# A change to a kernel

A Trainium2 kernel in raw Bass. Each change is traced through the code before it is run; then its result is given, and at the end why.

## The inputs

From the reference program:

~~~python
D_MODEL = 2048
BATCH = 1
SEQ = 256
DEPTH = 1
N_MEM = 256
NORM_EPS = 1e-6
SSD_WIDTH = D_MODEL // 2
SSD_HEAD_DIM = 64
SSD_HEADS = SSD_WIDTH // SSD_HEAD_DIM
SSD_GROUPS = 2
SSD_HEADS_PER_GROUP = SSD_HEADS // SSD_GROUPS
SSD_STATE = 128
SSD_CONV = 4
SSD_CHUNK = 128
SSD_CONV_DIM = SSD_WIDTH + 2 * SSD_GROUPS * SSD_STATE
SSD_IN = SSD_WIDTH + SSD_CONV_DIM + SSD_HEADS
RWKV_WIDTH = D_MODEL - SSD_WIDTH
RWKV_HEAD_DIM = 64
RWKV_HEADS = RWKV_WIDTH // RWKV_HEAD_DIM
RWKV_DECAY_RANK = 96
RWKV_AAA_RANK = 96
RWKV_GATE_RANK = 256
RWKV_IN = 3 * RWKV_WIDTH + RWKV_DECAY_RANK + RWKV_AAA_RANK + RWKV_GATE_RANK
RWKV_LN_EPS = 64e-5
MIX_WIDTH = SSD_WIDTH + RWKV_WIDTH
D_IN = SSD_IN + RWKV_IN
XATTN_HEADS = 4
XATTN_HEAD_DIM = D_MODEL // XATTN_HEADS
D_FF = 4 * D_MODEL
GRID_W = 64
CTX_LEN = 256
D_MIX = D_MODEL
HEAD_DIM = 128
NA_WIDTH = D_MIX // 2
NA_HEADS = NA_WIDTH // HEAD_DIM
NA_KH = 8
NA_KW = 16
FN_WIDTH = D_MIX // 4
FN_GROUPS = 4
HY_ORDER = 2
HY_BANDS = 16
def setup_inputs(seed=0):
    out = dict(first_inputs(seed))
    for name, value in second_inputs(seed + 1).items():
        if name != "x":
            out[name + "_2"] = value
    return out
def setup_inputs(seed=0):
    import zlib
    import numpy as np
    out = dict(_drawn_inputs(seed))
    spreads = {}
    factors = {'norm_mix_g': 2.709,
     'ssd_conv_b': 6.753,
     'ssd_norm_g': 4.999,
     'rwkv_w2': 7.308,
     'rwkv_a0': 4.184,
     'rwkv_k_k': 4.581,
     'rwkv_k_a': 3.123,
     'rwkv_ln_w': 8.0,
     'rwkv_ln_b': 8.0,
     'norm_x_g': 8.0,
     'norm_mem_g': 8.0,
     'norm_ffn_g': 3.398,
     'final_norm_g': 2.852,
     'norm1_g_2': 8.0,
     'norm2_g_2': 21.844,
     'na_rpb_2': 64.0,
     'hy_conv_b_2': 40.078,
     'hy_b1_2': 7.274,
     'hy_b2_2': 8.0,
     'hy_freq_2': 8.0,
     'hy_bias_2': 8.0,
     'mix_norm_g_2': 35.392,
     'ffn_conv_b_2': 24.304,
     'final_norm_g_2': 20.679}
    for name, (base, spread) in spreads.items():
        noise = np.random.default_rng([zlib.crc32(name.encode()), seed]).standard_normal(out[name].shape)
        drawn = base * np.exp(spread * noise) if base else spread * noise
        out[name] = jnp.asarray(drawn.astype(out[name].dtype))
    for name, factor in factors.items():
        out[name] = (out[name] * factor).astype(out[name].dtype)
    return out
~~~

## The kernel

This version passes the check below. Parts that the changes do not touch are left out, as marked.

~~~python
from contextlib import ExitStack
from itertools import accumulate, islice
import concourse.bass as bass
from concourse import mybir
F32 = mybir.dt.float32
F32R = mybir.dt.float32r
ACT = mybir.ActivationFunctionType
ALU = mybir.AluOpType
AX_X = mybir.AxisListType.X
ADD, SUB, MUL, MAX, MIN = ALU.add, ALU.subtract, ALU.mult, ALU.max, ALU.min
P = 128
T = 256
# ... lines 13 to 29 left out
COLS = [("norm_mix_g", 16), ("conv_w", 48), ("conv_b", 12), ("ssd_g", 8), ("ssd_d", 8), ("dt_bias", 1),
# ... lines 31 to 34 left out
        ("hy_b2", 1), ("hy_freq", 1), ("one", 1), ("eps6", 1), ("eps64", 1), ("zero", 1)]
MATS = ["ident", "ones", "bones"]
MATS1 = ["cm", "l1", "t1", "t2", "t4", "t8", "t16", "t32", "strict", "incl"]
def offsets(items):
    out, at = {}, 0
# ... lines 40 to 43 left out
class Count:
    def __init__(self, sem, by):
        self.sem, self.by, self.n, self.points, self.total = sem, by, 0, {}, 0
    def up(self, *points):
        self.n += self.by
        for point in points:
            self.points[point] = self.n
        return self.sem, self.by
    def at(self, *point):
        return self.sem, self.points.get(point[0] if len(point) == 1 else point, self.by)
    def now(self):
        return self.sem, self.n
    def end(self):
        return self.sem, max(self.total, self.by)
# ... lines 58 to 135 left out
def build(nc, A_, out):
    top = ExitStack()
    with top:
# ... lines 139 to 144 left out
        def scope(side="left"):
# ... lines 146 to 148 left out
        PSUM = top.enter_context(nc.psum_tensor("psum", [P, 8, 512], F32))
# ... lines 150 to 156 left out
        MT = new("mats", [P, len(MATS) * P])
# ... lines 158 to 161 left out
        ident, ones, bones = (MT[:, i * P:(i + 1) * P] for i in range(3))
# ... lines 163 to 194 left out
        rk, new = scope("right")
# ... lines 196 to 218 left out
        LD, CC, IC, KK, RT = (new(n, [P, 4, T]) for n in ("rld", "rc", "ric", "rkk", "rrt"))
        BT, KT, VT, AT = (new(n, [P, 2, 512]) for n in ("rbt", "rkt", "rvt", "rat"))
        LA, MB, MK, XI = (new(n, [P, 2, 512]) for n in ("rla", "rmb", "rmk", "rxt"))
# ... lines 222 to 228 left out
        SQR, RN, KM = (t[:, :, :].rearrange("p a n -> p (a n)").rearrange("p (j t) -> p j t", t=T) for t in (LA, MB, MK))
        B2, K2R = SQR, KM
        G2 = CC[:, :, :].rearrange("p a t -> p (a t)").rearrange("p (k n) -> p k n", k=2)
        M1C = M1[:, 0:len(MATS1) * P].rearrange("p (i t) -> p i t", t=P)
        mask = {n: M1C[:, i, 0:64] for i, n in enumerate(["eye"] + MATS1[1:])}
# ... lines 234 to 236 left out
        xt, new = scope("right")
        XT = new("xt", [P, 16, T])
        r0, new = scope("right")
# ... lines 240 to 254 left out
        r1, new = scope("right")
# ... lines 256 to 302 left out
        GP = new("gp", [P, 4, T + 2])
# ... lines 304 to 308 left out
        def col(name, j=0, rows=P):
            return PK[0:rows, off[name] + j:off[name] + j + 1]
# ... lines 311 to 316 left out
        fn, spt, ssd, mem, rw, mx = (Stage(count, n) for n in ("fnorm", "spec", "ssd", "mem", "rwkv", "mix"))
        res, xat, ctx, ff1, sn = (Stage(count, n) for n in ("res", "xattn", "ctx", "ffn1", "norm2"))
        inn, nat, hyn, fou, mgd, ff2 = (Stage(count, n) for n in ("inner", "na", "hyena", "fourier", "merged", "ffn2"))
# ... lines 320 to 323 left out
        d_xt, d_kx, d_cx, d_ms, d_df, d_fc, d_sp, d_out = (landing(n) for n in ("xt", "kx", "cx", "ms", "df", "fc", "sp", "out"))
# ... lines 325 to 330 left out
        def plan(name, w, k0, kt, spans, by, together=1):
            PL[name] = []
            for group in [spans[:together]] + [[span] for span in spans[together:]]:
                ck = min(CS // group[0][1], 4)
                ids = [[] for _ in group]
                for (c0, n), mine in zip(group, ids):
                    PL[name].append((len(blocks_made), c0, n, mine))
                    blocks_made.append(by)
                for k in range(0, kt, ck):
                    m = min(ck, kt - k)
                    for (c0, n), mine in zip(group, ids):
# ... lines 342 to 370 left out
        made(plan("xo", "xattn_wo", 0, 16, cols(0, 2048, 256), "v", 2))
# ... lines 372 to 394 left out
        def landed(e, i):
            e.wait_ge(w_in[i % NR].sem, 16 * (i // NR + 1))
# ... lines 397 to 481 left out
        def gemm_wide_p(e, blocks, X, need, carry=None, each_k=False):
            for i, bi, ci, g, n, k0, m, ids in in_order(blocks):
# ... lines 484 to 491 left out
                for j, kk in [(j, kk) for kk in range(m) for j in range(nt)] if singly else [(j, kk) for j in range(nt) for kk in range(m)]:
# ... lines 493 to 496 left out
                    e.matmul(both_of(g, j), w_hi[:, kk, s:s + 128], X[:, k, :], start=k == 0, stop=False, skip_group_check=True)
                    x = e.matmul(first_of(g, j), w_lo[:, kk, s:s + 128], X[:, k, 0:T], start=False, stop=last, skip_group_check=True)
# ... lines 499 to 559 left out
        def ada_first_v(e):
            e.wait_ge(*d_mt.at("all"))
            e.reduce_max(CB[:, :], ident.rearrange("p (c r) -> p r c", r=32)[:, 0:2, :], AX_X).then_inc(*ada.v.up("comb"))
# ... lines 563 to 660 left out
        def norm_a(e, s, src, tmp, rs, n_eps, H, gain=None, shift=None, need=None):
            if need:
                need(e)
            e.activation(tmp[:, 0:4, :], src[:, 0:4, :], ACT.Square).then_inc(*s.a.up(("sq", 0)))
            yield
            for g in range(1, 4):
                if g > 1:
                    e.wait_ge(*s.g.at("sum", g - 1))
                e.activation(tmp[:, 4:8, :], src[:, 4 * g:4 * g + 4, :], ACT.Square).then_inc(*s.a.up(("sq", g)))
# ... lines 670 to 724 left out
        def norm_v(e, s, src, tmp, rs, H, L, gain, shift, free=None, gains=None):
# ... lines 726 to 737 left out
            yield from normed_v(e, s, src, tmp, rs, H, L, gain, shift)
        def normed_v(e, s, src, tmp, rs, H, L, gain, shift):
# ... lines 740 to 743 left out
            for g in range(4):
# ... lines 745 to 747 left out
                if shift:
                    x = e.tensor_tensor(t, src[:, 4 * g:4 * g + 4, :], bc(rs, 1, [P, 4, T]), MUL)
                else:
                    for j in range(4):
                        x = e.scalar_tensor_tensor(t[:, j, :], src[:, 4 * g + j, :], gain(4 * g + j), rs, MUL, MUL)
# ... lines 753 to 760 left out
        def sums_a(e, s, src, tmp, rs, rc=None, weight=None):
            e.activation(tmp[:, 0:4, :], src[:, 0:4, :], ACT.Square).then_inc(*s.a.up(("sq", 0)))
            yield weight
            for g in range(1, 4):
                if g > 1:
                    e.wait_ge(*s.g.at("sum", g - 1))
                e.activation(tmp[:, 4:8, :], src[:, 4 * g:4 * g + 4, :], ACT.Square).then_inc(*s.a.up(("sq", g)))
# ... lines 768 to 871 left out
        def spectrum_v(e):
            d = [HD[:, i, :] for i in range(3)]
            yield
            for layer, bias in enumerate(("hy_b1", "hy_b2")):
                e.wait_ge(*spt.p.at("layer", layer))
                e.tensor_scalar(d[0], PSUM[0:64, 6 + layer, 0:T], col(bias, rows=64), col("hy_freq", rows=64), ADD,
# ... lines 878 to 887 left out
                e.tensor_scalar(d[0], d[0], 3.1415925, -3.1415925, MIN, MAX).then_inc(*spt.v.up(("turned", layer)))
# ... lines 889 to 902 left out
        def spectrum_a(e):
            d = [HD[:, i, :] for i in range(3)]
            yield
            for layer in range(2):
                e.wait_ge(*spt.v.at("turned", layer))
# ... lines 908 to 943 left out
        def ssd_v(e):
# ... lines 945 to 956 left out
            e.tensor_scalar(d[0], d[0], col("dt_bias", rows=16), None, ADD).then_inc(*ssd.v.up())
# ... lines 958 to 977 left out
            for c in range(2):
                e.wait_ge(*ssd.p.at("xt", c))
# ... lines 980 to 985 left out
            for c in range(2):
# ... lines 987 to 992 left out
                for b in range(4, 8):
                    h4 = slice(4 * b - 16, 4 * b - 12)
# ... lines 995 to 1039 left out
        def ssd_a(e):
# ... lines 1041 to 1045 left out
            e.activation(d[2][:, 0:1], col("a_log", rows=16), ACT.Exp)
# ... lines 1047 to 1050 left out
            e.activation(d[1], d[1], ACT.Ln, bias=col("one", rows=16)).then_inc(*ssd.a.up("ln"))
# ... lines 1052 to 1058 left out
            for c in range(2):
# ... lines 1060 to 1063 left out
                for b in range(4, 8):
                    h4 = slice(4 * b - 16, 4 * b - 12)
# ... lines 1066 to 1091 left out
        def ssd_p(e):
# ... lines 1093 to 1099 left out
            for c in range(2):
                e.transpose(PSUM[:, 4, 32 * c:32 * c + 16], d[0][:, 128 * c:128 * c + 128], ident[0:16, 0:16])
                x = e.transpose(PSUM[:, 4, 32 * c + 16:32 * c + 32], CSR[:, 128 * c:128 * c + 128], ident[0:16, 0:16])
            x.then_inc(*ssd.p.up("dtt"))
            e.wait_ge(*ssd.a.at("xs", 3))
            for c in range(2):
                for g in range(2):
                    sl = slice(3 + 128 * c, 131 + 128 * c)
# ... lines 1108 to 1110 left out
            for g in range(2):
                x = e.transpose(PSUM[:, 6, g * 128:g * 128 + 128], XB[:, 8 + g, 3:131], ident)
# ... lines 1113 to 1115 left out
            for c in range(2):
# ... lines 1117 to 1120 left out
                for j in range(8):
                    x = e.transpose(PSUM[:, 4 + 2 * c + j // 4, (j % 4) * 128:(j % 4) * 128 + 128],
                                    XB[:, j, 3 + 128 * c:131 + 128 * c], ident)
                x.then_inc(*ssd.p.up(("xt", c)))
# ... lines 1125 to 1161 left out
            for b in range(4, 8):
                for j in (2 * b - 8, 2 * b - 7):
                    for c in range(2):
                        x = e.transpose(PSUM[:, b, (j % 2) * T + 128 * c:(j % 2) * T + 128 * c + 128],
                                        YK[:, c, 128 * j:128 * j + 128], ident)
                x.then_inc(*ssd.p.up(("yt", b)))
            yield
            for g in range(2):
                yield
                e.wait_ge(*ssd.a.at("zsq", g))
                for i in range(4):
                    x = e.matmul(PSUM[:, 4 + g, 0:T], ones, ZZ[:, 4 * g + i, :], start=i == 0, stop=i == 3)
                x.then_inc(*ssd.p.up(("ss", g)))
                yield
        def row(j):
            return (j + 2) % 28
        def UU(a, b):
            return RK[:, row(a):row(a) + b - a, 1:T + 1]
        def U(j):
            return RK[:, row(j), 1:T + 1]
        def two(b):
            return PSUM[:, b:b + 2, :].rearrange("p b (j t) -> p (b j) t", t=T)
        def flat(t):
            return t.rearrange("p a t -> p (a t)")
        LEVELS = (2, 4, 8, 16, 32)
        def m8(n):
            return bc(mask[n], 1, [P, 8, 64])
        def m24(n):
            return bc(bc(mask[n], 1, [P, 4, 64]), 1, [P, 2, 4, 64])
        def by8(t):
            return t.rearrange("p (h t) -> p h t", t=64)
        def by24(t):
# ... lines 1194 to 1199 stand in the diff
                self.key, self.b0, self.b1 = (hf, tq), 4 + 2 * tq, 5 + 2 * tq
                self.LT, self.LV = flat(KK[:, :, :])[:, c], flat(IC[:, :, :])[:, c]
                self.X = flat(RK[:, row(8 + 4 * hf):row(8 + 4 * hf) + 4, :])[:, c]
                self.Z, self.ML, self.XT = X4[:, tq, :], X4[:, 2 + tq, :], XI[:, tq, :]
                self.LA, self.MB, self.MK = LA[:, tq, :], MB[:, tq, :], MK[:, tq, :]
                self.A, self.B, self.K, self.V = AT[:, tq, :], BT[:, tq, :], KT[:, tq, :], VT[:, tq, :]
                self.W, self.Q, self.G, self.C = self.Z, self.ML, self.X, self.A
        def load_w2(e, hf):
            c = slice(512 * hf, 512 * hf + 512)
            e.dma_start(BT[0:96, 0, :], A_["rw2"][:, c]).then_inc(*d_w2.up())
            e.dma_start(KT[0:96, 0, :], A_["ra2"][:, c]).then_inc(*d_w2.up(("half", hf)))
        def mixing_g(e):
            e.tensor_tensor(M1C[:, 1:10, 0:64], M1C[:, 1:10, 0:64], M1C[:, 1:10, 64:128], ADD).then_inc(*rw.g.up())
            e.tensor_tensor(M1C[:, 0, 0:64], ident[:, 0:64], ident[:, 64:128], ADD).then_inc(*rw.g.up("masks"))
            for n in range(14):
                e.wait_ge(*ev_v.at("rwkv", 2 * n + 1))
                if n > 2:
                    e.wait_ge(*rw.v.at("mix", n - 3))
                e.tensor_tensor(RING[n % 3], RK[:, row(2 * n):row(2 * n) + 2, 0:T], UU(2 * n, 2 * n + 2), SUB).then_inc(*rw.g.up(("shift", n)))
        def half_g(e, hf):
            c0, p0 = 512 * hf, 4 * hf
            rr, kq = UU(p0, p0 + 4), UU(8 + p0, 12 + p0)
            pce = bc(PCE[:, :, :], 3, [P, 4, 4, 64])
            yield
            yield 0.5
            yield
# ... lines 1226 to 1237 left out
            e.tensor_tensor(IC[:, :, :], IC[:, :, :], KK[:, :, :], MUL).then_inc(*rw.g.up(("ick", hf)))
            yield
            e.wait_ge(*rw.v.at("b", hf))
            e.tensor_tensor(B2.rearrange("p j (n t) -> p j n t", t=64), IC[:, :, :].rearrange("p j (n t) -> p j n t", t=64), pce,
                            MUL).then_inc(*rw.g.up(("b2", hf)))
            e.wait_ge(*rw.v.at("kt", hf))
            e.tensor_tensor(K2R.rearrange("p j (n t) -> p j n t", t=64), CC[:, :, :].rearrange("p j (n t) -> p j n t", t=64), pce,
# ... lines 1245 to 1249 left out
            e.wait_ge(*rw.p.at("mk", hf, 1))
            e.dma_start(G2, A_["rg2"].rearrange("(k p) n -> p k n", p=P)[:, :, c0:c0 + 512]).then_inc(*d_g2.up(("half", hf)))
# ... lines 1252 to 1257 left out
            if hf:
                e.wait_ge(*rw.p.at("s3", 1))
                e.dma_start(XT[:, :, :], A_["x"]).then_inc(*d_xt.up("all"))
            yield f"half{hf}"
        def pair_g(e, hf, tq):
# ... lines 1263 to 1267 left out
            e.tensor_tensor(by8(t.ML), by8(t.LT), m8("t2"), MUL).then_inc(*rw.g.up(("ml", *t.key, 2)))
# ... lines 1269 to 1271 left out
            for s in LEVELS:
                yield 0.5
                if s < 32:
                    e.wait_ge(*rw.p.at("z", *t.key, s))
                    e.tensor_tensor(by8(t.ML), by8(t.LT), m8(f"t{2 * s}"), MUL).then_inc(*rw.g.up(("ml", *t.key, 2 * s)))
                yield 0.5
            e.tensor_tensor(EP[:, tq, :].rearrange("p (j c) -> p j c", c=64), bc(mask["eye"], 1, [P, 4, 64]),
# ... lines 1279 to 1291 left out
        def half_v(e, hf):
# ... lines 1293 to 1299 left out
            e.tensor_scalar(LD[:, :, :], LD[:, :, :], -0.6065306597126334, None, MUL).then_inc(*rw.v.up())
            e.wait_ge(*rw.v.now())
            for j in range(4):
                x = e.tensor_tensor_scan(CC[:, j, :], rm64, LD[:, j, :], 0.0, MUL, ADD)
# ... lines 1304 to 1306 left out
            e.tensor_tensor(LD[:, :, :], CC[:, :, :], LD[:, :, :], SUB).then_inc(*rw.v.up(("cum", hf)))
# ... lines 1308 to 1313 left out
            e.tensor_copy(PCE[:, :, :], RT[:, :, 63::64]).then_inc(*rw.v.up(("pce", hf)))
            yield 0.5
            e.wait_ge(*rw.v.at("pce", hf))
            e.tensor_tensor(RT[:, :, :], RT[:, :, :], rr, MUL).then_inc(*rw.v.up(("rt", hf)))
# ... lines 1318 to 1327 left out
            e.scalar_tensor_tensor(LD[:, :, :], LD[:, :, :], -1.0, KK[:, :, :], MUL, MUL).then_inc(*rw.v.up(("al", hf)))
# ... lines 1329 to 1331 left out
            e.tensor_tensor(IC[:, :, :], IC[:, :, :], CC[:, :, :], MUL).then_inc(*rw.v.up(("b", hf)))
            e.tensor_tensor(CC[:, :, :], CC[:, :, :], kq, MUL).then_inc(*rw.v.up(("kt", hf)))
# ... lines 1334 to 1344 left out
            e.wait_ge(*rw.p.at("y2", hf, 3))
            chunk_sum(e, 3, 5, hf)
            yield
            e.wait_ge(*rw.p.at("mu", hf))
            e.scalar_tensor_tensor(LD[:, :, :], two(4), -1.0 / 64, LD[:, :, :], MUL, ADD).then_inc(*rw.v.up(("centred", hf)))
            yield
            e.wait_ge(*rw.a.at("sd", hf))
            e.reciprocal(IC[:, :, :], IC[:, :, :]).then_inc(*rw.v.up())
            e.wait_ge(*rw.v.now())
            e.tensor_tensor(LD[:, :, :], LD[:, :, :], IC[:, :, :], MUL).then_inc(*rw.v.up(("normed", hf)))
            yield
            e.wait_ge(*rw.a.at("ln", hf))
            e.tensor_tensor(rr, rr, LD[:, :, :], ADD).then_inc(*rw.v.up())
            e.wait_ge(*rw.v.now())
            e.wait_ge(*rw.p.at("gate", hf))
            e.tensor_tensor(rr, rr, two(4), MUL).then_inc(*rw.v.up(("out", hf)))
            yield f"half{hf}"
        def chunk_sum(e, n, bank, hf):
            y = LD[:, :, 64 * n:64 * n + 64]
            e.wait_ge(*rw.a.at("y1", hf, n // 2))
            e.tensor_tensor(y, y, PSUM[:, bank, 0:T].rearrange("p (j t) -> p j t", t=64), ADD).then_inc(*rw.v.up(("y", hf, n)))
        def pair_v(e, hf, tq):
            t = Pair(hf, tq)
            yield 0.5
            yield 0.5
            e.wait_ge(*rw.g.at("masks"))
# ... lines 1371 to 1393 stand in the diff
                e.tensor_tensor(t.XT, t.XT, PSUM[:, t.b0, :], ADD).then_inc(*rw.v.up(("xt", *t.key, s)))
                if s < 32:
# ... lines 1396 to 1402 stand in the diff
            e.wait_ge(*rw.g.at("ep", *t.key))
            e.tensor_tensor(t.G[:, 0:T], PSUM[:, 4 + 2 * tq + cl, 0:T], EP[:, tq, :], ADD).then_inc(*rw.v.up(("g", *t.key)))
            for c in (0, 1) if tq else (1,):
                r = RT[:, :, 128 * tq + 64 * c:128 * tq + 64 * c + 64]
                x = e.tensor_tensor(r, r, PSUM[:, 4 + 2 * tq + c, T:512].rearrange("p (j t) -> p j t", t=64), ADD)
            x.then_inc(*rw.v.up(("ym", *t.key)))
            yield 0.5
            yield 0.5
        def mixing_a(e):
            e.wait_ge(*rw.v.at("mix", 13))
            e.activation(TW[:, :], RK[0:96, row(24), 1:T + 1], ACT.Tanh)
            e.activation(UU(26, 28), UU(26, 28), ACT.Sigmoid).then_inc(*rw.a.up("tw"))
        def half_a(e, hf):
            p0 = 4 * hf
            yield
            e.wait_ge(*rw.p.at("w2", hf))
            for j in range(4):
                x = e.activation(LD[:, j, :], two(4)[:, j, :], ACT.Sigmoid, bias=col("w0", p0 + j))
            x.then_inc(*rw.a.up(("ld", hf)))
            yield 0.5
            e.wait_ge(*rw.p.at("a2", hf))
            for j in range(4):
                x = e.activation(IC[:, j, :], two(6)[:, j, :], ACT.Sigmoid, bias=col("a0", p0 + j))
            x.then_inc(*rw.a.up(("ic", hf)))
            yield
# ... lines 1428 to 1436 left out
            for j in range(4):
                x = e.activation(KM[:, j, :], IC[:, j, :], ACT.Identity, scale=col("k_a", p0 + j), bias=OK[:, p0 + j:p0 + j + 1])
# ... lines 1439 to 1441 left out
            e.activation(LD[:, :, :], LD[:, :, :], ACT.Exp).then_inc(*rw.a.up(("eld", hf)))
            yield 0.5
            e.activation(RT[:, :, :], CC[:, :, :], ACT.Exp).then_inc(*rw.a.up(("rt", hf)))
            e.activation(CC[:, :, :], CC[:, :, :], ACT.Exp, scale=-1.0).then_inc(*rw.a.up(("ec", hf)))
# ... lines 1446 to 1462 left out
            e.activation(KK[:, :, :], LD[:, :, :], ACT.Square).then_inc(*rw.a.up(("vsq", hf)))
            yield
            e.wait_ge(*rw.p.at("var", hf))
            e.activation(IC[:, :, :], two(6), ACT.Sqrt, bias=col("eps64"), scale=1.0 / 64).then_inc(*rw.a.up(("sd", hf)))
            e.wait_ge(*rw.v.at("normed", hf))
            for j in range(4):
                x = e.activation(LD[:, j, :], LD[:, j, :], ACT.Identity, scale=col("ln_w", p0 + j), bias=col("ln_b", p0 + j))
            x.then_inc(*rw.a.up(("ln", hf)))
            yield
            yield f"half{hf}"
        def pair_a(e, hf, tq):
            t = Pair(hf, tq)
            e.wait_ge(*rw.p.at("at", *t.key))
            e.activation(t.A, PSUM[:, t.b0, :], ACT.Copy)
            e.wait_ge(*rw.p.at("vt", *t.key))
            e.activation(t.V, PSUM[:, t.b1, :], ACT.Copy).then_inc(*rw.a.up(("vt", *t.key)))
            yield 0.5
            e.wait_ge(*rw.p.at("bt", *t.key))
            e.activation(t.B, PSUM[:, t.b0, :], ACT.Copy)
            e.wait_ge(*rw.p.at("kt", *t.key))
            e.activation(t.K, PSUM[:, t.b1, :], ACT.Copy).then_inc(*rw.a.up(("kt", *t.key)))
            yield 0.5
            e.wait_ge(*rw.p.at("x", *t.key))
            e.activation(by24(t.LT), both_banks(tq, 0), ACT.Copy).then_inc(*rw.a.up(("lt", *t.key)))
            yield 0.5
            yield 0.5
# ... lines 1489 to 1499 stand in the diff
            e.activation(t.C.rearrange("p (b n) -> p b n", b=2), PSUM[:, t.b0:t.b0 + 2, 0:T], ACT.Copy).then_inc(*rw.a.up(("c", *t.key)))
            e.activation(LD[:, :, 128 * tq:128 * tq + 128].rearrange("p j (b t) -> p b j t", b=2), both_banks(tq, 1),
                         ACT.Copy).then_inc(*rw.a.up(("y1", *t.key)))
            yield 0.5
        def half_p(e, hf):
            p0 = 4 * hf
            yield
            e.wait_ge(*d_w2.at("half", hf))
            e.wait_ge(*rw.a.at("tw"))
            e.wait_ge(*rw.v.at("mix", 13))
            if hf:
                e.wait_ge(*rw.v.at("out", 0))
            for j in range(4):
                x = e.matmul(two(4)[:, j, :], BT[0:96, 0, 128 * j:128 * j + 128], TW[:, :], start=True, stop=True)
            x.then_inc(*rw.p.up(("w2", hf)))
            for j in range(4):
                x = e.matmul(two(6)[:, j, :], KT[0:96, 0, 128 * j:128 * j + 128], RK[0:96, row(25), 1:T + 1], start=True, stop=True)
            x.then_inc(*rw.p.up(("a2", hf)))
            yield 0.5
            yield
            yield 0.5
            yield 0.5
            yield
            e.wait_ge(*rw.a.at("sq", hf))
            for j in range(4):
# ... lines 1525 to 1541 left out
            for n, key in ((1, "s2"), (2, "s3")):
                if n == 1:
                    e.wait_ge(*rw.a.at("y1", hf, 1))
                    e.wait_ge(*rw.v.at("ym", hf, 1))
                else:
                    e.wait_ge(*rw.v.at("s2", hf))
                for h in range(8):
                    q, j = h % 2, h // 2
                    x = e.matmul(PSUM[64 * q:64 * q + 64, 2 + 2 * n, 64 * j:64 * j + 64], cell(pairs[n // 2].G, q, 64 * j),
                                 cell(states[n], q, 64 * j), start=True, stop=True)
                x.then_inc(*rw.p.up((key, hf)))
                with_state(e, hf, n, 3 + 2 * n, states[n])
                yield
            e.wait_ge(*rw.v.at("s3", hf))
            e.wait_ge(*rw.v.at("y", hf, 1))
            with_state(e, hf, 3, 5, states[3])
            yield
            e.wait_ge(*rw.v.at("y", hf, 3))
            for j in range(4):
                x = e.matmul(two(4)[:, j, :], bones, LD[:, j, :], start=True, stop=True)
            x.then_inc(*rw.p.up(("mu", hf)))
            yield
            e.wait_ge(*rw.a.at("vsq", hf))
            for j in range(4):
                x = e.matmul(two(6)[:, j, :], bones, KK[:, j, :], start=True, stop=True)
            x.then_inc(*rw.p.up(("var", hf)))
            yield
            e.wait_ge(*d_g2.at("half", hf))
            for j in range(4):
                for k in range(2):
                    x = e.matmul(two(4)[:, j, :], G2[:, k, 128 * j:128 * j + 128], U(26 + k), start=k == 0, stop=k == 1)
            x.then_inc(*rw.p.up(("gate", hf)))
# ... lines 1574 to 1581 stand in the diff
                x = e.matmul(PSUM[64 * q:64 * q + 64, bank, 64 * j:64 * j + 64], cell(state, q, 64 * j),
                             RT[64 * q:64 * q + 64, j, 64 * n:64 * n + 64], start=True, stop=True)
            x.then_inc(*rw.p.up(("y2", hf, n)))
        def pair_p(e, hf, tq):
            t = Pair(hf, tq)
# ... lines 1587 to 1609 stand in the diff
                    for h in range(8):
                        q, j = h % 2, h // 2
                        for c in chunks_of:
                            x = e.matmul(PSUM[64 * q:64 * q + 64, b0 + c, T * half + 64 * j:T * half + 64 * j + 64],
                                         cell(left, c, left_at(h)), cell(right, c, right_at(h)), stop=n == len(terms) - 1,
                                         start=len(terms) == 1 or half == 0 and n == 0 and j == 0, skip_group_check=True)
                return x
            natural = lambda h: 64 * h
# ... lines 1618 to 1624 stand in the diff
            e.wait_ge(*rw.g.at("b2", hf))
            turned(b0, B2, "bt")
            e.wait_ge(*rw.g.at("k2", hf))
            turned(b1, K2R, "kt")
            yield 0.5
            e.wait_ge(*rw.a.at("kt", *key))
            inner(0, IC, LD)
            inner(1, LD, IC).then_inc(*rw.p.up(("x", *key)))
            yield 0.5
            e.wait_ge(*rw.a.at("lt", *key))
            e.wait_ge(*rw.v.at("xm", *key))
            inner(0, CC, LD)
# ... lines 1637 to 1674 stand in the diff
        def xk_evac_v(e, g, q, t, what):
            e.wait_ge(*mm.at("tile", g, q))
            if t > 3:
                e.wait_ge(*d_stg[t % 4].at("kx", t - 4))
            e.tensor_tensor(stage(t), tile_of(g, q), RS2, MUL).then_inc(*ev_v.up((what, g), ("kx", t)))
        def xk_store_a(e, t):
            e.wait_ge(*ev_v.at("kx", t))
            e.dma_start(KXD[:, t, :], stage(t)).then_inc(*d_stg[t % 4].up(("kx", t)))
        def xv_evac_a(e, g, r, bi, n, what):
            u = 2 * bi + r
            e.wait_ge(*mm.at("tile", g, r))
            e.wait_ge(*(d_stg[u % 4].at("vx", u - 4) if u > 3 else d_stg[u].at("kx", 12 + u)))
            e.activation(stage(u), tok_tile(g, r, n), ACT.Copy, scale=RC2[:, 2 * r:2 * r + 1]).then_inc(*ev_a.up((what, g)))
            e.wait_ge(*ev_a.now())
            e.dma_start(VXD[:, r, n * bi:n * bi + n], stage(u)).then_inc(*d_stg[u % 4].up(("vx", u), "all"))
        def mixed_of(g):
            return YS[:, 4 * g:4 * g + 4, :] if g < 2 else UU(4 * g - 8, 4 * g - 4)
        def mix_a(e, g):
            e.wait_ge(*mm.at("chunk", PL["xv"][-1][3][g][0]))
            if g > 1:
                e.wait_ge(*rw.v.at("out", g - 2))
            e.activation(HH[:, 4 * g:4 * g + 4, :], mixed_of(g), ACT.Copy).then_inc(*mx.a.up(("hi", g)))
        def mix_v(e, g):
            e.wait_ge(*mx.a.at("hi", g))
            e.tensor_tensor(HL[:, 4 * g:4 * g + 4, :], mixed_of(g), HH[:, 4 * g:4 * g + 4, :].bitcast(F32), SUB).then_inc(*mx.v.up(("lo", g)))
        def add_v(e, name, g, q, t, what, scale=None):
            e.wait_ge(*mm.at("tile", g, q))
            for n, half in enumerate((second_of(g, q), first_of(g, q))):
                if n:
                    e.wait_ge(*ev_v.now())
                if scale is None:
                    x = e.tensor_tensor(XT[:, t, :], half, XT[:, t, :], ADD)
                else:
                    x = e.scalar_tensor_tensor(XT[:, t, :], half, scale(t), XT[:, t, :], MUL, ADD)
                x.then_inc(*(ev_v.up((what, g), ("x", name, t)) if n else ev_v.up()))
        def first_part_v(e, g, q, t, what):
            e.wait_ge(*mm.at("tile", g, q))
            e.scalar_tensor_tensor(XT[:, t, :], tile_of(g, q), MOD[:, 32 + t, 0:1], XT[:, t, :], MUL, ADD).then_inc(*ev_v.up((what, g)))
        def squares_a(e, name, t, acc, sq, key, gain=None):
# ... lines 1714 to 1716 left out
            e.activation(acc if t == 0 else sq[:, t % 2, :], XT[:, t, :], ACT.Square,
# ... lines 1718 to 1724 left out
        def operand_a(e, name, t, gain):
            e.activation(GH[:, t, :], XT[:, t, :], ACT.Copy, scale=col(gain, t)).then_inc(*res.a.up(("hi", name, t)))
        def operand_v(e, name, t, gain):
            e.wait_ge(*res.a.at("hi", name, t))
            e.scalar_tensor_tensor(GL[:, t, :], XT[:, t, :], col(gain, t), GH[:, t, :].bitcast(F32), MUL,
# ... lines 1730 to 1733 left out
        def factor_p(e, name, acc, bank=4, key="acc"):
# ... lines 1735 to 1749 left out
        def xhead_p(e, hd):
# ... lines 1751 to 1763 left out
            for st in range(2):
# ... lines 1765 to 1767 left out
                for m in range(2):
                    x = e.transpose(PSUM[:, 4 + st, 128 * m:128 * m + 128], p[:, 128 * m:128 * m + 128], ident)
# ... lines 1770 to 1838 left out
        def up_evac_v(e, i, g, q, t, what):
# ... lines 1840 to 1842 left out
            if i == 0 and t == 0:
                e.wait_ge(*res.v.at("rs", "xo"))
            e.wait_ge(*ev_v.now())
            e.scalar_tensor_tensor(r, r, 0.0, RS[:, 0, :], MAX, MUL).then_inc(*ev_v.up(("up", i, t)))
# ... lines 1847 to 1855 left out
        def up_post_a(e, i, t):
            r = RB[:, t % 4, :]
            if t == 0:
                product_done(e, f"dn{i - 1}" if i else "xo")
# ... lines 1860 to 1892 left out
        def inner_v(e):
# ... lines 1894 to 1909 left out
            yield from normed_v(e, inn, XT, TM, RS[:, 1, :], GH, GL, None, True)
            for j in range(16):
                x = e.scalar_tensor_tensor(XT[:, j, :], XT[:, j, :], col("final_g", j), rx, MUL, MUL)
# ... lines 1913 to 1915 left out
        def k2_evac_a(e, half, g, q, t, what):
            e.wait_ge(*mm.at("tile", g, q))
            e.activation(K2[:, t, T * half:T * half + T], tile_of(g, q), ACT.Copy).then_inc(*ev_a.up((what, g), ("k2", half)))
        def v2_evac_a(e, half, g, r, bi, n, what):
            e.wait_ge(*mm.at("tile", g, r))
            e.activation(V2[:, 2 * half + r, n * bi:n * bi + n], tok_tile(g, r, n), ACT.Copy).then_inc(*ev_a.up((what, g), ("v2", half)))
# ... lines 1922 to 1944 left out
        def na_p(e, h):
# ... lines 1946 to 1958 left out
            for u in (2 * h, 2 * h + 1):
# ... lines 1960 to 1963 left out
                for k in range(4):
                    x = e.transpose(PSUM[:, 5, 128 * k:128 * k + 128], p[:, 128 * k:128 * k + 128], ident)
# ... lines 1966 to 2167 left out
        def hyena_p(e):
            yield from idle(4)
            for o in range(2):
# ... lines 2171 to 2174 left out
                for tq in range(2):
                    for j in range(4):
                        x = e.transpose(PSUM[:, 4 + tq, 128 * j:128 * j + 128], HY[:, j, 1 + 128 * tq:129 + 128 * tq], ident)
# ... lines 2178 to 2219 left out
        def second_v(e, lo_to):
            i0 = PL["ga0"][0][3][0][0]
            def one(j):
                e.scalar_tensor_tensor(TMA[:, j, :], XT[:, j, :], gain2(j), RSA[:, 0, :], MUL, MUL).then_inc(*sn.v.up(("t", j)))
# ... lines 2224 to 2227 left out
            def four(g):
                if g > 1:
                    e.wait_ge(*(sn.v.at("lo1", 3) if g == 2 else sn.v.at("lo", g - 2)))
                e.tensor_tensor(tmp2(g), XT[:, 4 * g:4 * g + 4, :], bc(RSA[:, 0, :], 1, [P, 4, T]), MUL).then_inc(*sn.v.up(("scaled", g)))
# ... lines 2232 to 2238 left out
            one(0)
            one(1)
            low_one(0)
            one(2)
            low_one(1)
            one(3)
# ... lines 2245 to 2273 left out
        def gate_post_v(e, i, t):
            gt = 11 * i + t
            b = CV[:, t % 2, :]
            src = GP[:, t % 4, :]
# ... lines 2278 to 2281 left out
            e.tensor_scalar(b, src[:, 2:T + 2], col("ff_cw", 88 + gt), None, MUL).then_inc(*ff2.v.up())
            e.wait_ge(*ff2.v.now())
            e.scalar_tensor_tensor(b, src[:, 1:T + 1], col("ff_cw", 44 + gt), b, MUL, ADD).then_inc(*ff2.v.up())
            e.wait_ge(*ff2.v.now())
            e.scalar_tensor_tensor(b, src[:, 0:T], col("ff_cw", gt), b, MUL, ADD).then_inc(*ff2.v.up(("conv", gt)))
# ... lines 2287 to 2317 left out
        def sync(e):
# ... lines 2319 to 2326 left out
            for j in range(3, 16, 4):
                e.wait_ge(*sn.v.at("final", j))
                e.dma_start(out[:, j - 3:j + 1, :], XT[:, j - 3:j + 1, :]).then_inc(*d_out.up())
            e.wait_ge(*d_out.end())
        def tensor(e):
# ... lines 2332 to 2342 left out
            side.beside(weave(gemm_tok_p(e, PL["xv"], [(HH, HL, slice(0, 128)), (HH, HL, slice(128, 256))], lambda e, k: None),
# ... lines 2344 to 2357 left out
            side.beside(gemm_wide_p(e, PL["xo"][0:2], HX, lambda e, k: e.wait_ge(*xat.v.at("o", 4 * (k // 4) + 3))), 2.0)
            side.rest()
            for _ in gemm_wide_p(e, PL["xo"][2:], HX, lambda e, k: None):
                pass
            side = Side(idle(6), norm_p(e, ctx, TM, lambda e: e.wait_ge(*res.a.at("rt", "xo"))))
            extra = mod_p(e, "ada2", ACM, WA)
            for i in range(4):
# ... lines 2365 to 2367 left out
                side.beside(weave(gemm_wide_p(e, PL[f"up{i}"], GX, lambda e, k: None if i else e.wait_ge(*res.v.at("lo", "xo", k)),
                                              (lambda e, ci: ci == 3 and factor_p(e, "xo", ACC[:, :])) if i == 0 else None),
# ... lines 2370 to 2383 left out
            made(weave(gemm_tok_p(e, PL["v2c"], [(CH, CL, slice(0, 128)), (CH, CL, slice(128, 256))], lambda e, k: None), extra, WC))
            made(weave(gemm_p(e, PL["k2x"], [(GH, GL)], lambda e, k: e.wait_ge(*inn.v.at("lo", k // 4))), extra, WC))
            made(weave(gemm_tok_p(e, PL["v2x"], [(GH, GL, slice(0, 128)), (GH, GL, slice(128, 256))], lambda e, k: None), extra, WC))
# ... lines 2387 to 2419 left out
        def vector(e):
# ... lines 2421 to 2457 left out
            side.beside(stream(e, lo_to, 2, PL["xo"][0:2], lambda e, g, q, t, what: add_v(e, "xo", g, q, t, what)), 2.0)
            side.rest()
            product_done(e, "xq")
            def xo_first(e, ci):
                if ci < 4:
                    operand_v(e, "xo", ci, "norm_ffn_g")
            for _ in stream(e, lo_to, 2, PL["xo"][2:], lambda e, g, q, t, what: add_v(e, "xo", g, q, 4 + t, what),
                            lambda e, t: operand_v(e, "xo", 4 + t, "norm_ffn_g"), xo_first):
                pass
            def xo_carry(e, ci):
                if ci < 2:
                    operand_v(e, "xo", 14 + ci, "norm_ffn_g")
                if ci == 3:
                    factor_v(e, "xo", RS[:, 0, :])
# ... lines 2472 to 2532 left out
            for j in range(16):
                x = e.scalar_tensor_tensor(XT[:, j, :], XT[:, j, :], col("final_g2", j), RSA[:, 0, :], MUL, MUL)
                if j % 4 == 3:
                    x.then_inc(*sn.v.up(("final", j)))
        def scalar(e):
# ... lines 2538 to 2576 left out
            side.beside(stream(e, hi_to, 3, PL["xo"][0:2]), 2.0)
            side.rest()
            product_done(e, "xq")
            for _ in stream(e, hi_to, 3, PL["xo"][2:], None, lambda e, t: next_a(e, "xo", 4 + t, "norm_ffn_g"),
                            lambda e, ci: ci < 4 and next_a(e, "xo", ci, "norm_ffn_g")):
                pass
            def xo_carry(e, ci):
                if ci < 2:
                    next_a(e, "xo", 14 + ci, "norm_ffn_g")
                if ci == 3:
                    factor_a(e, "xo", RS[:, 0, :])
# ... lines 2588 to 2659 left out
        def gpsimd(e):
# ... lines 2661 to 2690 left out
            for t in range(16):
                squares_g(e, "xo", t, ACC[:, :], SQ2, "acc")
# ... lines 2693 to 2739 left out
def _layout(inp):
# ... lines 2741 to 2755 left out
    one = np.ones((128, 1), f)
    parts = {
# ... lines 2758 to 2767 left out
        "hy_b2": padded(a["hy_b2_2"]), "hy_freq": padded(a["hy_freq_2"]), "one": one, "eps6": one * f(1e-6),
        "eps64": one * f(64e-5), "zero": np.zeros((128, 1), f),
# ... lines 2770 to 2773 left out
    d["mats"] = np.concatenate([np.eye(128), np.ones((128, 128)), (r // 64 == c // 64)], axis=1).astype(f)
# ... lines 2775 to 2782 left out
    d["sel"] = np.repeat(np.eye(16), 128, axis=1).astype(f)
# ... lines 2784 to 2789 left out
    th = np.pi * np.outer(t, 2 * k + 1) / 512.0
# ... lines 2791 to 2795 left out
    cl, sl = np.cos(w * (np.outer(t, t) % 256)), np.sin(w * (np.outer(t, t) % 256))
    q = np.arange(128)
    cd, sd = (fn(2 * np.pi / 128 * (np.outer(q, q) % 128)) for fn in (np.cos, np.sin))
# ... lines 2799 to 2838 left out
~~~

## The check

Each version is built for the chip and then run in the instruction-level simulator with its race detector on. The run must end, and the outputs must be finite and agree with the reference within bounds. A version can fail by a data race, a semaphore race, a deadlock, NaN or inf, wrong values, a read of memory that it has not written, or a refusal by the build. The simulator fills memory that was never written with NaN and refuses most reads of bytes that still belong to an earlier tile.

## Change 1, to the kernel above

~~~diff
--- before.py
+++ after.py
@@ -1194,6 +1194,8 @@
             return t.rearrange("p (b j t) -> p b j t", b=2, t=64)
         def both_banks(tq, half):
             return PSUM[:, 4 + 2 * tq:6 + 2 * tq, T * half:T * half + T].rearrange("p b (j t) -> p b j t", t=64)
+        def both_parities(t, half):
+            return PSUM[:, t.b0:t.b0 + 2, T * half:T * half + T].rearrange("p b (q r) -> p b q r", q=2)
         class Pair:
             def __init__(self, hf, tq):
                 c = slice(512 * tq, 512 * tq + 512)
@@ -1371,23 +1373,23 @@
             e.wait_ge(*rw.p.at("x", *t.key))
             e.wait_ge(*rw.a.at("lt", *t.key))
             e.tensor_tensor(by24(t.X), both_banks(tq, 1), m24("l1"), MUL).then_inc(*rw.v.up(("xm", *t.key)))
-            e.tensor_tensor(by8(t.XT), by8(t.LT), m8("t1"), MUL).then_inc(*rw.v.up())
-            e.wait_ge(rw.v.sem, rw.v.n - 1)
+            e.wait_ge(*rw.v.now())
             e.tensor_tensor(by8(t.X), by8(t.X), m8("eye"), ADD).then_inc(*rw.v.up(("x", *t.key, 1)))
-            e.wait_ge(rw.v.sem, rw.v.n - 1)
-            e.tensor_tensor(by8(t.XT), by8(t.XT), m8("eye"), ADD).then_inc(*rw.v.up(("xt", *t.key, 1)))
             yield 0.5
             e.wait_ge(*rw.p.at("mb", *t.key))
             e.tensor_tensor(by24(t.LA), both_banks(tq, 0), m24("strict"), MUL).then_inc(*rw.v.up(("la", *t.key)))
             e.tensor_tensor(by24(t.MB), both_banks(tq, 1), m24("incl"), MUL).then_inc(*rw.v.up(("mb", *t.key)))
             yield 0.5
             e.wait_ge(*rw.p.at("mk", *t.key))
+            e.tensor_tensor(by24(t.XT), both_banks(tq, 1), m24("t1"), MUL).then_inc(*rw.v.up())
             e.tensor_tensor(by24(t.MK), both_banks(tq, 0), m24("incl"), MUL).then_inc(*rw.v.up(("mk", *t.key)))
+            e.wait_ge(rw.v.sem, rw.v.n - 1)
+            e.tensor_tensor(by8(t.XT), by8(t.XT), m8("eye"), ADD).then_inc(*rw.v.up(("xt", *t.key, 1)))
             yield 0.5
             for s in LEVELS:
                 if s == 2:
                     e.wait_ge(*rw.p.at("lv", *t.key))
-                    e.tensor_copy(t.LV, PSUM[:, t.b1, :]).then_inc(*rw.v.up(("lv", *t.key)))
+                    e.tensor_copy(crossed(t.LV), both_parities(t, 1)).then_inc(*rw.v.up(("lv", *t.key)))
                 yield 0.5
                 e.wait_ge(*rw.p.at("zx", *t.key, s))
                 e.wait_ge(*rw.v.at("xt", *t.key, s // 2))
@@ -1396,7 +1398,7 @@
                     e.tensor_tensor(t.X, t.X, PSUM[:, t.b1, :], ADD).then_inc(*rw.v.up(("x", *t.key, s)))
                 yield 0.5
             e.wait_ge(*rw.p.at("w", *t.key))
-            e.tensor_copy(t.W, PSUM[:, t.b1, :]).then_inc(*rw.v.up(("w", *t.key)))
+            e.tensor_copy(crossed(t.W), both_parities(t, 1)).then_inc(*rw.v.up(("w", *t.key)))
             yield 0.5
             cl = 1 - tq
             e.wait_ge(*rw.p.at("ym", *t.key))
@@ -1489,11 +1491,11 @@
             yield 0.5
             for s in LEVELS:
                 e.wait_ge(*rw.p.at("z", *t.key, s))
-                e.activation(t.Z, PSUM[:, t.b0, :], ACT.Copy).then_inc(*rw.a.up(("z", *t.key, s)))
+                e.activation(crossed(t.Z), both_parities(t, 0), ACT.Copy).then_inc(*rw.a.up(("z", *t.key, s)))
                 yield 0.5
                 yield 0.5
             e.wait_ge(*rw.p.at("q", *t.key))
-            e.activation(t.Q, PSUM[:, t.b0, :], ACT.Copy).then_inc(*rw.a.up(("q", *t.key)))
+            e.activation(crossed(t.Q), both_parities(t, 0), ACT.Copy).then_inc(*rw.a.up(("q", *t.key)))
             yield 0.5
             yield 0.5
             e.wait_ge(*rw.p.at("y1", *t.key))
@@ -1574,8 +1576,11 @@
             yield f"half{hf}"
         def cell(t, r, c):
             return t[64 * r:64 * r + 64, c:c + 64]
+        ORDER = (0, 2, 1, 3)
         def slot(h):
-            return 256 * (h % 2) + 64 * (h // 2)
+            return 256 * (h % 2) + 64 * ORDER[h // 2]
+        def crossed(t):
+            return t.rearrange("p (q b r) -> p b q r", q=2, b=2)
         def with_state(e, hf, n, bank, state):
             for h in range(8):
                 q, j = h % 2, h // 2
@@ -1587,23 +1592,44 @@
             key, b0, b1 = t.key, t.b0, t.b1
             tsl = slice(128 * tq, 128 * tq + 128)
             vv = UU(16 + 4 * hf, 20 + 4 * hf)
-            def turned(b, src, name):
+            def turned(b, src, name, swapped=False):
                 for j in range(4):
-                    x = e.transpose(PSUM[:, b, 128 * j:128 * j + 128], src[:, j, tsl], ident)
+                    if swapped and j % 2:
+                        for c in range(2):
+                            ts = slice(128 * tq + 64 * c, 128 * tq + 64 * c + 64)
+                            x = e.matmul(PSUM[64 - 64 * c:128 - 64 * c, b, 128 * j:128 * j + 128], src[:, j, ts], ident, start=True,
+                                         stop=True)
+                    else:
+                        x = e.transpose(PSUM[:, b, 128 * j:128 * j + 128], src[:, j, tsl], ident)
                 x.then_inc(*rw.p.up((name, *key)))
-            def inner(half, left, right):
+            def inner(half, left, right, swapped=False):
                 for h in range(8):
                     q, j = h % 2, h // 2
+                    at = T * half + 64 * ORDER[j]
                     for c in range(2):
                         ts = slice(128 * tq + 64 * c, 128 * tq + 64 * c + 64)
-                        x = e.matmul(PSUM[64 * c:64 * c + 64, b0 + q, T * half + 64 * j:T * half + 64 * j + 64],
+                        o = 1 - c if swapped and j % 2 else c
+                        x = e.matmul(PSUM[64 * o:64 * o + 64, b0 + q, at:at + 64],
                                      left[64 * q:64 * q + 64, j, ts], right[64 * q:64 * q + 64, j, ts], start=True, stop=True)
                 return x
-            def within(b, left, left_at, right, right_at, out_at):
-                for h in range(8):
-                    for c in range(2):
-                        x = e.matmul(PSUM[64 * c:64 * c + 64, b, out_at(h):out_at(h) + 64], cell(left, c, left_at(h)),
-                                     cell(right, c, right_at(h)), start=True, stop=True)
+            def one(b, h, c, left, left_at, right, right_at, at, rows, out):
+                r, o = (c ^ rows, c ^ out) if h // 2 % 2 else (c, c)
+                return e.matmul(PSUM[64 * o:64 * o + 64, b, at:at + 64], cell(left, r, left_at(h)), cell(right, r, right_at(h)),
+                                start=True, stop=True)
+            def by_parity(half, left, left_at, right, right_at, rows, out):
+                for i in range(4):
+                    for b, j in ((0, i // 2 * 2), (1, i // 2 * 2 + 1)):
+                        q = i % 2
+                        for c in range(2):
+                            x = one(b0 + b, 2 * j + q, c, left, left_at, right, right_at, T * half + 128 * q + 64 * (j // 2), rows, out)
+                return x
+            def step_xt(h):
+                for c in range(2):
+                    x = one(b0, h, c, t.Z, slot, t.XT, slot, slot(h), 1, 1)
+                return x
+            def step_x(h):
+                for c in range(2):
+                    x = one(b1, h, c, t.XT, slot, t.Z, slot, slot(h), 1, 0)
                 return x
             def outer(half, terms, chunks_of):
                 for n, (left, left_at, right, right_at) in enumerate(terms):
@@ -1618,7 +1644,7 @@
             if tq == 1:
                 e.wait_ge(*rw.v.at("bo", hf))
             e.wait_ge(*rw.v.at("al", hf))
-            turned(b0, LD, "at")
+            turned(b0, LD, "at", True)
             turned(b1, vv, "vt")
             yield 0.5
             e.wait_ge(*rw.a.at("vt", *key))
@@ -1637,38 +1663,47 @@
             inner(1, IC, RT).then_inc(*rw.p.up(("mb", *key)))
             yield 0.5
             e.wait_ge(*rw.v.at("mb", *key))
-            inner(0, CC, RT).then_inc(*rw.p.up(("mk", *key)))
+            inner(0, CC, RT)
+            inner(1, IC, LD, True).then_inc(*rw.p.up(("mk", *key)))
             yield 0.5
             for s in LEVELS:
                 e.wait_ge(*rw.g.at("ml", *key, s))
                 e.wait_ge(*rw.v.at("x", *key, s // 2))
                 if s == 2:
                     e.wait_ge(*rw.v.at("mk", *key))
-                within(b0, t.ML, slot, t.X, slot, slot).then_inc(*rw.p.up(("z", *key, s)))
+                by_parity(0, t.ML, slot, t.X, slot, 0, 1).then_inc(*rw.p.up(("z", *key, s)))
                 if s == 2:
-                    within(b1, t.LA, slot, t.V, natural, natural).then_inc(*rw.p.up(("lv", *key)))
+                    by_parity(1, t.LA, slot, t.V, natural, 0, 1).then_inc(*rw.p.up(("lv", *key)))
                 yield 0.5
                 e.wait_ge(*rw.a.at("z", *key, s))
                 e.wait_ge(*rw.v.at("xt", *key, s // 2))
                 if s == 2:
                     e.wait_ge(*rw.v.at("lv", *key))
-                x = within(b0, t.Z, slot, t.XT, slot, slot)
                 if s < 32:
-                    x = within(b1, t.XT, slot, t.Z, slot, slot)
+                    for ha, hb in zip((0, 1, 4, 5), (2, 3, 6, 7)):
+                        step_xt(ha)
+                        step_x(hb)
+                    for h in (2, 3, 6, 7):
+                        step_xt(h)
+                    for h in (0, 1, 4, 5):
+                        x = step_x(h)
+                else:
+                    for h in range(8):
+                        x = step_xt(h)
                 x.then_inc(*rw.p.up(("zx", *key, s)))
                 yield 0.5
             e.wait_ge(*rw.v.at("xt", *key, 32))
-            within(b0, t.XT, slot, t.A, natural, natural).then_inc(*rw.p.up(("q", *key)))
-            within(b1, t.XT, slot, t.LV, natural, natural).then_inc(*rw.p.up(("w", *key)))
+            by_parity(0, t.XT, slot, t.A, natural, 1, 0).then_inc(*rw.p.up(("q", *key)))
+            by_parity(1, t.XT, slot, t.LV, slot, 1, 0).then_inc(*rw.p.up(("w", *key)))
             yield 0.5
             e.wait_ge(*rw.a.at("q", *key))
             e.wait_ge(*rw.v.at("w", *key))
-            outer(0, [(t.Q, natural, t.B, natural)], (1 - tq,))
-            outer(1, [(t.Q, natural, t.MB, slot)], (0, 1) if tq else (1,)).then_inc(*rw.p.up(("ym", *key)))
+            outer(0, [(t.Q, slot, t.B, natural)], (1 - tq,))
+            outer(1, [(t.Q, slot, t.MB, slot)], (0, 1) if tq else (1,)).then_inc(*rw.p.up(("ym", *key)))
             yield 0.5
             e.wait_ge(*rw.v.at("ym", *key))
-            outer(0, [(t.B, natural, t.W, natural), (t.K, natural, t.V, natural)], (0, 1)).then_inc(*rw.p.up(("c", *key)))
-            outer(1, [(t.W, natural, t.MB, slot), (t.V, natural, t.MK, slot)], (0, 1)).then_inc(*rw.p.up(("y1", *key)))
+            outer(0, [(t.B, natural, t.W, slot), (t.K, natural, t.V, natural)], (0, 1)).then_inc(*rw.p.up(("c", *key)))
+            outer(1, [(t.W, slot, t.MB, slot), (t.V, natural, t.MK, slot)], (0, 1)).then_inc(*rw.p.up(("y1", *key)))
             yield 0.5
         def stage(u):
             return STG[:, u % 4 // 2, T * (u % 2):T * (u % 2) + T]
~~~

### Trace

1. Hunks in order.
 - `both_parities(t, half)`: a view of half (0 or 1) of banks `t.b0`, `t.b1`.
 - `pair_v` start: `XT` is no longer made from `LT`; it comes from PSUM half 1 at the "mk" stage.
 - `pair_v` "lv" and "w": the copies read half 1 of both banks instead of all of `b1`.
 - `pair_a` "z" and "q": the evacuations read half 0 of both banks instead of all of `b0`.
 - `slot` reorders heads by `ORDER`; `crossed` is a destination view.
 - `turned`, `inner`: odd j may have its two chunks' rows exchanged. `within` is replaced by `one`, `by_parity`, `step_xt`, `step_x`.
 - `pair_p`: an extra `inner(1, IC, LD, True)` before "mk"; z, lv, q, w go through `by_parity`; `outer` uses `slot` for Q, W, LV.

2. Do the views match the layouts? `slot(h)` is 256q + 64·ORDER[j]: for q=0 and j = 0,1,2,3 it gives 0, 128, 64, 192, that is 256q + 128·(j%2) + 64·(j//2). `by_parity` puts head 2j+q in bank b0+j%2 at T·half + 128q + 64(j//2). `both_parities` is (b, q, r of 128), and `crossed` maps (q b r) to (b, q, r). Head h=5 (q=1, j=2): bank b0, column 192, crossed to 256 + 0 + 64 = 320; slot(5) = 256 + 64 = 320. The layouts agree. `inner` writes bank b0+q at 64·ORDER[j], and `by24` lands it at the same slot.

3. Do the exchanged rows meet? `inner(1, IC, LD, True)` puts chunk c of odd j at rows 64(1−c), so XT has odd j exchanged. `one(..., rows, out)` reads rows c^rows and writes c^out for odd j. Z: rows 0 and out 1, reading unexchanged ML and X and writing exchanged Z. XT step: rows 1, out 1, exchanged throughout. X step: reads exchanged XT and Z, writes unexchanged X. q: exchanged XT and A (`turned(b0, LD, "at", True)`), out 0. w: exchanged XT and LV (lv written with out 1), out 0. `outer` sees unexchanged Q and W. The algebra holds.

4. Do two row tiles of TensorE meet in one bank and quadrant? z in bank b0 (even j): row c to output rows c. In b1 (odd j): row c to 1−c. Each quadrant of a bank has one row tile. `step_x` in b1: heads 2,3,6,7 send row tile 1 to rows 0–63; heads 0,1,4,5 send row tile 0 there. Between the two groups lie the eight matmuls of `for h in (2, 3, 6, 7): step_xt(h)`, on b0. That spacing is deliberate; it is not the first concern.

5. Vector counts. "xm" gives n=k and `rw.v.now()` waits for k. At "mk": the unnamed XT product gives m+1, "mk" gives m+2, and the wait `rw.v.n - 1` is m+1, so the eye addition follows the product. The PE's wait on "mk" (m+2) also covers the XT read of half 1. "xt",1 is m+3, awaited before the first `step_xt`. `inner(1, IC, LD, True)` overwrites half 1 after `rw.v.at("mb")`. These are ordered.

6. Which banks are live between "z" and "lv" at s=2? Before the change, z filled `b0`, lv filled `b1`, ACT read `b0` and VectorE read `b1`. Now PE runs `by_parity(0, ...).then_inc(... ("z", *key, s))` and directly afterwards `by_parity(1, t.LA, slot, t.V, ...)`, with no wait between. For tq=0 the banks are 4 and 5: z takes columns 0–255 of both, lv columns 256–511 of both.
 ACT waits only for `rw.p.at("z", *t.key, s)`, then runs `e.activation(crossed(t.Z), both_parities(t, 0), ACT.Copy)`, reading banks 4 and 5 on all 128 partitions. Meanwhile PE has sixteen matmuls of lv to write into banks 4 and 5 on both 64-row halves.

7. Can disjoint columns close that question? The Trainium skill's PSUM page says that a TensorE write against a ScalarE read in one bank × quadrant raises `PSUM_COLLISION` even at disjoint columns, and asks for guarding by bank. Both accesses cover quadrants 0–3, so quadrants do not separate them. PE's next wait, `rw.a.at("z", *key, s)`, stands after the lv matmuls and the yield. Nothing printed orders ACT's read against those sixteen writes; the wait on z releases ACT exactly as PE starts them.

8. Is VectorE in the same state? It waits for "lv" and then copies `both_parities(t, 1)` from banks 4 and 5; it does not wait for `rw.a.at("z", ...)`. ACT may still be reading half 0 of the same banks. Read against read also counts on that page.

9. Later levels. s=4: z alone in half 0 of both banks, then PE waits for ACT before `step_xt`; VectorE has nothing to read there. No overlap. z at s=4 waits for `("x", *key, 2)`, which follows the XT and X reads of both banks. This place is ordered.

10. End of the pair. `by_parity(0, t.XT, slot, t.A, ...)` signals "q", and `by_parity(1, ...)` for "w" follows without a wait, in the same two banks. ACT reads half 0 on "q"; VectorE reads half 1 on "w". The pattern of step 6 recurs. By contrast, ACT waits for "y1" before reading the "c" half, and VectorE waits for "lt" before reading half 1 at "xm"; both lines keep other engines off a bank still in use.

11. Does the longer read of IC matter? `inner(1, IC, LD, True)` reads all four j of IC one stage later than the "mb" product did, while `t.LV` is half of IC: pair 0 writes `flat(IC)[:, 0:512]`, which is j=0,1, and pair 1's `inner` also reads those. VectorE's wait for pair 0 names only pair 0's "lv". Whether pair 1's "mk" stands earlier on PE depends on how the pairs are woven, and those lines are left out. This stays open, of the same kind as step 6.

12. Operand legality: the new destinations and sources are [P,2,2,128] views in SBUF or PSUM, read by ACT and VectorE, with fp32 data; the matmul in `turned` contracts 128 rows to 64 outputs in one bank. VectorE's products take one PSUM input each. No refusal is visible.

13. Weighing: arithmetic, slots and counts close. First met is the bank conflict after "z" at s=2 of pair (0, 0): TensorE writes lv into banks 4 and 5 while ScalarE reads z from them, unordered and released by that very semaphore. The "q"/"w" pair repeats it, and the IC reuse is a possible further race. The forecast is a failure by data race, in its bank-conflict form.

Verdict before the run: it fails with a data race (chance of passing: 13 in 100).

### Result

The version failed with a data race.

~~~text
PsumBankConflict: PSUM bank conflict (core 0): Activation READ(psum) and the earlier PE WRITE(psum) both use PSUM bank 4, partitions 0-31, and nothing orders them: the earlier instruction is PE instruction #3145 and engine Activation is only synchronized with PE instructions through #3132.
Prior Instruction I-5706 :  PE Matmult out=[dt.float32@psum_set+2496:[[4096, 64], [1, 64]]] in=[dt.float32@rvt_set+320:[[1024, 64], [1, 64]], dt.float32@rla_set+320:[[1024, 64], [1, 64]]] start_tensor_calc=True stop_tensor_calc=True tile_size=(64, 64) tile_position=(0, 0) 
Current Instruction I-29897 : ACT Activation wait:S[s_rwkv_pe]>=19 out=[dt.float32@rx4_set:[[2048, 128], [128, 2], [256, 2], [1, 128]]] in=[dt.float32@psum_set+2048:[[4096, 128], [512, 2], [1, 256]], 0, 1, 0] func=ActivationFunctionType.Copy  update:S[s_rwkv_act]++1
~~~

## Trying a fix

Steps 6, 8 and 10 found it: Activation's `s_rwkv_pe` wait of 19 reaches PE #3132, z's last matmul; #3145 is lv's thirteenth, bank 4. ScalarE must await the second product and VectorE ScalarE's read, at lv and w; step 11's IC reuse gets a wait too.

~~~diff
--- before.py
+++ after.py
@@ -1390,4 +1390,7 @@
                 if s == 2:
                     e.wait_ge(*rw.p.at("lv", *t.key))
+                    e.wait_ge(*rw.a.at("z", *t.key, s))
+                    if tq == 0:
+                        e.wait_ge(*rw.p.at("mk", hf, 1))
                     e.tensor_copy(crossed(t.LV), both_parities(t, 1)).then_inc(*rw.v.up(("lv", *t.key)))
                 yield 0.5
@@ -1399,4 +1402,5 @@
                 yield 0.5
             e.wait_ge(*rw.p.at("w", *t.key))
+            e.wait_ge(*rw.a.at("q", *t.key))
             e.tensor_copy(crossed(t.W), both_parities(t, 1)).then_inc(*rw.v.up(("w", *t.key)))
             yield 0.5
@@ -1492,8 +1496,11 @@
             for s in LEVELS:
                 e.wait_ge(*rw.p.at("z", *t.key, s))
+                if s == 2:
+                    e.wait_ge(*rw.p.at("lv", *t.key))
                 e.activation(crossed(t.Z), both_parities(t, 0), ACT.Copy).then_inc(*rw.a.up(("z", *t.key, s)))
                 yield 0.5
                 yield 0.5
             e.wait_ge(*rw.p.at("q", *t.key))
+            e.wait_ge(*rw.p.at("w", *t.key))
             e.activation(crossed(t.Q), both_parities(t, 0), ACT.Copy).then_inc(*rw.a.up(("q", *t.key)))
             yield 0.5
~~~

At both places the banks now pass from TensorE to ScalarE to VectorE, and the existing waits on z with lv and on q with w return them to TensorE. No count changes. A deadlock is the new risk, chiefly from pair 0's wait for pair 1's `mk`; the generators' matching yields make it unlikely. The two row tiles that `step_x` sends into `b1` could be a second fault that the first one hid. Chance of passing: 80 in 100.

The patched version failed with a data race.

~~~text
PsumBankConflict: PSUM bank conflict (core 0): PE WRITE(psum) and the earlier PE WRITE(psum) both use PSUM bank 5, partitions 0-31, and nothing orders them: the earlier instruction is PE instruction #3227 and engine PE is only synchronized with PE instructions through #3148. PSUM collision: two Tensor Engine matmuls from different row tiles (stationary operands at SBUF partitions 64 and 0, tiling mode 64x64) write the same PSUM bank quadrant (partitions 0-63 and 0-63) without ordering. The PE array runs different row tiles of one tiling mode concurrently; on trn2 this is NRT error 1004 (PSUM_COLLISION) at 4 or more fp32 columns per matmul and silently wrong sums at 1-2 columns. Order the two with a semaphore wait, or put them on different banks. (neuron-cc's scheduler fences such pairs, in a pass concourse does not run; Tile serializes the accesses to each PSUM bank.)
[cut]
~~~

### A second try, on top of the first

The first conflict is gone, and one that it hid shows: step 4 saw it and took spacing for order. PE is synchronized through #3148, lv's sixteenth matmul and the last that the wait on z now covers. PE #3227 likely belongs to the first `step_x` group, in bank 5, pair 0's `b1`. For heads 2, 3, 6, 7 `one` reads rows 64(1-c) and writes rows 64c; for heads 0, 1, 4, 5 it reads and writes rows 64c. So partitions 0-63 take row tile 64, then row tile 0. The eight `step_xt` matmuls between them only space the groups. The repair must make the second group wait for the first group's completion; an increment on its last `step_x` keeps both groups and the interleaving. The cut message does not show the instructions.

~~~diff
--- before.py
+++ after.py
@@ -1690,7 +1690,9 @@
                     for ha, hb in zip((0, 1, 4, 5), (2, 3, 6, 7)):
                         step_xt(ha)
-                        step_x(hb)
+                        x = step_x(hb)
+                    x.then_inc(*rw.p.up())
                     for h in (2, 3, 6, 7):
                         step_xt(h)
+                    e.wait_ge(*rw.p.now())
                     for h in (0, 1, 4, 5):
                         x = step_x(h)
~~~

The wait names the count that the first group's last matmul raises, so TensorE starts the second group in `b1` only after the first has landed. No yield stands between, so `now()` is that count. Named points shift with the extra increments and stay consistent. At the next level z already waits for x, which follows `zx`. In `b0` each quadrant keeps one row tile. A later conflict or a wrong value in a part not yet reached remains possible. Chance of passing: 84 in 100.

The patched version passed the check.

The pass confirms the patches for both reported faults: the bank waits and the TensorE self-wait (not run on a chip). Only the self-wait differs between the last two versions, which bears out the place that the second try called likely. The patched version gives up ScalarE's read of z beside the lv matmuls, and the two engines' concurrent copies, with q and w alike. No run tested alone the q/w waits, VectorE's wait for ScalarE's read of z, or VectorE's wait for pair 1's "mk": that last one guards against a reuse resting on left-out weaving, and may order more than needed.

## Why change 1 failed

The Trainium skill's PSUM page forbids a TensorE write beside a ScalarE read, or two engines' reads, in one bank and quadrant, disjoint columns included. Before the change `within` kept z in `b0` and lv in `b1`, and q and w likewise.

The second rule, from that page and the second message: TensorE writes from different row tiles of one tiling mode into one bank quadrant need a wait or an explicit drain, not spacing. `within` read and wrote the same row half c.

A chip would be harmed when such accesses overlap in time (not run).

The trace in hindsight. The forecast was right. Steps 6 and 7 decided it.

One clause is false, and the forecast does not rest on it: step 1 lists LV among the operands for which `outer` uses `slot`, but `outer` takes no LV; `by_parity(1, t.XT, slot, t.LV, slot, 1, 0)` reads it for w.

Step 4 left too early. It asked the right question and saw both row tiles in b1, and "it is not the first concern" holds, since the other conflict was reported first. But the checker did object once that one was gone: spacing by eight matmuls is no order, and the patched version adds a wait.

The second places, steps 8 and 10, are ordered in the patched version: ScalarE waits for TensorE's second product, and VectorE for ScalarE's read. Step 11 rested on left-out weaving. The patched version adds a wait there, so its pass does not show whether that race existed.

To carry over. When a change spreads two matmul results over the same two PSUM banks by columns, check that the first reader's read is ordered by a wait, on either side, with every matmul of the second result into the bank quadrants that it reads, and that two engines never read one bank quadrant unordered. Check too that TensorE writes from different row tiles of one tiling mode into one bank quadrant have a semaphore wait that covers the earlier write's completion, or an explicit drain, between them; matmuls placed between them do not replace it.
